# A change to a kernel

A Trainium2 kernel in raw Bass. Each change is traced through the code before it is run; then its result is given, and at the end why.

## The inputs

From the reference program:

~~~python
D_MODEL = 1024
BATCH = 1
SEQ = 2048
DEPTH = 2
EPS = 1e-6
GLA_HEADS = 4
GLA_DK = 64
GLA_DV = 128
GLA_GATE_RANK = 16
GLA_TAU = 16.0
GLA_CHUNK = 64
GLA_WIDTH = GLA_HEADS * GLA_DV
MLA_HEADS = 4
MLA_Q_RANK = 256
MLA_KV_RANK = 128
MLA_NOPE = 128
MLA_ROPE = 64
MLA_V = 128
MLA_QBLOCK = 128
MLA_WIDTH = MLA_HEADS * MLA_V
ROPE_THETA = 10000.0
SG_GROUPS = 8
SG_WIDTH = 2 * D_MODEL
SG_CHUNK = 128
N_EVEN = (DEPTH + 1) // 2
N_ODD = DEPTH // 2
EVEN_SPLITS = (GLA_HEADS * GLA_DK, GLA_HEADS * GLA_DK, GLA_WIDTH, GLA_GATE_RANK, GLA_GATE_RANK, GLA_WIDTH,
               MLA_Q_RANK, MLA_KV_RANK, MLA_ROPE, MLA_WIDTH)
EVEN_IN = sum(EVEN_SPLITS)
ODD_IN = 3 * SG_WIDTH
kernel_name = "hybrid_gla_mla_gmlp_encoder"
_drawn_inputs = setup_inputs
def setup_inputs(seed: int = 0) -> dict:
    key = jax.random.key(seed)
    ks = jax.random.split(key, 32)
    nrm = lambda k, shape, s: jax.random.normal(k, shape, jnp.float32) * s
    gain = lambda k, shape: 1.0 + nrm(k, shape, 0.02)
    D = D_MODEL
    x = nrm(ks[0], (BATCH, SEQ, D), 1.0)
    c = nrm(ks[1], (BATCH, D), 1.0)
    positions = jnp.arange(SEQ, dtype=jnp.int32)[None, :] + jax.random.randint(ks[2], (BATCH, 1), 0, 1024, jnp.int32)
    return {
        "x": x,
        "c": c,
        "positions": positions,
        "w_mod": nrm(ks[3], (DEPTH, D, 3 * D), 0.5 * D ** -0.5),
        "b_mod": nrm(ks[4], (DEPTH, 3 * D), 0.1),
        "g_pre": gain(ks[5], (DEPTH, D)),
        "g_post": gain(ks[6], (DEPTH, D)),
        "w_in_e": nrm(ks[7], (N_EVEN, D, EVEN_IN), D ** -0.5),
        "gla_w_gate_f": nrm(ks[8], (N_EVEN, GLA_GATE_RANK, GLA_HEADS * GLA_DK), GLA_GATE_RANK ** -0.5),
        "gla_b_gate_f": nrm(ks[9], (N_EVEN, GLA_HEADS * GLA_DK), 0.5),
        "gla_w_gate_b": nrm(ks[10], (N_EVEN, GLA_GATE_RANK, GLA_HEADS * GLA_DK), GLA_GATE_RANK ** -0.5),
        "gla_b_gate_b": nrm(ks[11], (N_EVEN, GLA_HEADS * GLA_DK), 0.5),
        "gla_g_norm": gain(ks[12], (N_EVEN, GLA_DV)),
        "mla_g_q": gain(ks[13], (N_EVEN, MLA_Q_RANK)),
        "mla_w_uq": nrm(ks[14], (N_EVEN, MLA_Q_RANK, MLA_HEADS * (MLA_NOPE + MLA_ROPE)), MLA_Q_RANK ** -0.5),
        "mla_g_kv": gain(ks[15], (N_EVEN, MLA_KV_RANK)),
        "mla_w_ukv": nrm(ks[16], (N_EVEN, MLA_KV_RANK, MLA_HEADS * (MLA_NOPE + MLA_V)), MLA_KV_RANK ** -0.5),
        "w_out_e": nrm(ks[17], (N_EVEN, GLA_WIDTH + MLA_WIDTH, D), (GLA_WIDTH + MLA_WIDTH) ** -0.5),
        "w_in_o": nrm(ks[18], (N_ODD, D, ODD_IN), D ** -0.5),
        "sg_g_norm": gain(ks[19], (N_ODD, SG_WIDTH)),
        "sg_b_norm": nrm(ks[20], (N_ODD, SG_WIDTH), 0.02),
        "sg_w_s": nrm(ks[21], (N_ODD, SG_GROUPS, SG_CHUNK, SG_CHUNK), SG_CHUNK ** -0.5),
        "sg_b_s": 1.0 + nrm(ks[22], (N_ODD, SG_GROUPS, SG_CHUNK), 0.1),
        "w_out_o": nrm(ks[23], (N_ODD, SG_WIDTH, D), SG_WIDTH ** -0.5),
    }
def setup_inputs(seed=0):
    import zlib
    import numpy as np
    out = dict(_drawn_inputs(seed))
    spreads = {}
    factors = {'g_pre': 3.381,
     'g_post': 6.079,
     'gla_g_norm': 8.0,
     'mla_g_q': 8.0,
     'mla_g_kv': 8.0,
     'sg_g_norm': 8.0,
     'sg_b_norm': 8.0,
     'sg_b_s': 2.708}
    for name, (base, spread) in spreads.items():
        noise = np.random.default_rng([zlib.crc32(name.encode()), seed]).standard_normal(out[name].shape)
        drawn = base * np.exp(spread * noise) if base else spread * noise
        out[name] = __import__('jax').numpy.asarray(drawn.astype(out[name].dtype))
    for name, factor in factors.items():
        out[name] = (out[name] * factor).astype(out[name].dtype)
    return out
~~~

## The kernel

This version passes the check below. Parts that the changes do not touch are left out, as marked.

~~~python
from contextlib import ExitStack
import numpy as np
import concourse.bass as bass
from concourse import mybir
F32 = mybir.dt.float32
F32R = mybir.dt.float32r
I32 = mybir.dt.int32
ALU = mybir.AluOpType
ACT = mybir.ActivationFunctionType
AX = mybir.AxisListType.X
ds = bass.ds
P = 128
D = 1024
S = 2048
KD = D // P
NT = S // P
NB = S // 512
EPS = 1e-6
TAU = 16.0
GH, DK, DV, RANK = 4, 64, 128, 16
MH, NOPE, ROPE, MV = 4, 128, 64, 128
# ... lines 22 to 31 left out
T_GA, T_GK, T_GQ, T_GV, T_CQ, T_CKV, T_GZ, T_MZ = 0, 1, 2, 5, 9, 11, 12, 16
O_RKR = 2 * RANK
N_TILES = 20
# ... lines 35 to 39 left out
def emit(nc, a, out):
    def scratch(name, shape):
        return nc.dram_tensor(name, shape, F32, kind="Internal").ap()
    projT = scratch("projT", (N_TILES, P, S))
    cumT = scratch("cumT", (4, P, S))
# ... lines 45 to 47 left out
    gla_vs = scratch("gla_vs", (NT, P, GH * DV + 2 * DV))
    gla_a = scratch("gla_a", (NT, P, GH, P))
    sg_v = scratch("sg_v", (S, SGW))
    sgT = scratch("sgT", (CT, P, S))
    with ExitStack() as ctx:
        def sem(name):
            return ctx.enter_context(nc.semaphore(name))
        def at(name, off, shape, dt=F32):
            return nc.alloc_sbuf_tensor_at(name, shape, dt, offset=off)
        K = 1024
        base = (nc.sbuf_base + 63) // 64 * 64
        ident = at("ident", base, [P, P])
        ones = at("ones", base + 512, [P, P])
# ... lines 61 to 72 left out
        X0 = H0 + 128 * K
# ... lines 74 to 90 left out
        PS = ctx.enter_context(nc.psum_tensor("PS", [P, 8, 512], F32))
# ... lines 92 to 187 left out
        def norm_act(act, m):
# ... lines 189 to 191 left out
            if k % 2 == 0:
# ... lines 193 to 197 left out
                act.activation(hTh[:, k, b], PS[:, h_bank(m), :], ACT.Identity, bias=mod_b[:, l, k:k + 1],
                               scale=mod_a[:, l, k:k + 1]).then_inc(s_hh, 1)
# ... lines 200 to 255 left out
        s_wlo = sem("s_wlo")
        s_pb = sem("s_pb")
        s_pev = sem("s_pev")
# ... lines 259 to 278 left out
        NBLK = 4 * N_TILES
# ... lines 280 to 371 left out
        gtots = at("gtots", X0 + 69 * K + 320, [P, 4, NT])
# ... lines 373 to 379 left out
        s_gm = sem("s_gm")
# ... lines 381 to 386 left out
        NG = 8
# ... lines 388 to 430 left out
        def gates_dve(dve, i):
            bank = 2 + 2 * (i % 2)
# ... lines 433 to 472 left out
        s_lk = [sem("s_lk%d" % s) for s in range(4)]
# ... lines 474 to 478 left out
        s_mm = sem("s_mm")
        s_ma = sem("s_ma")
        s_mb = sem("s_mb")
        s_las = [sem("s_las0"), sem("s_las1")]
        NU = 2 * NT
        def level_fe(sp, t, p):
            s, tok = t % 2 * 2 + p, slice(t * P, (t + 1) * P)
# ... lines 486 to 493 left out
        def level_kq(sp, t, p):
            s, tok = t % 2 * 2 + p, slice(t * P, (t + 1) * P)
# ... lines 496 to 501 left out
        def level_store(sp, y):
            t, p = y // 2, y % 2
            sp.wait_ge(s_ma, 5 * y + 5)
            sp.wait_ge(s_mb, y + 1)
            sp.dma_start(gla_a[t, :, 2 * p:2 * p + 2, :], l_att[:, p, :, :]).then_inc(s_las[p], 16)
# ... lines 507 to 535 left out
        def level_pe(pe, y):
            t, p = y // 2, y % 2
            pe.wait_ge(s_mq, y + 1)
            if t:
                pe.wait_ge(s_mm, y - 1)
                pe.wait_ge(s_mb, y - 1)
            pe.sem_inc(s_mlb, 1)
            for l in range(NLV + 1):
                o = (l - 1) % (NLV + 1) * HB
                for b in range(2):
                    mine = slice(HB * b, HB * b + HB)
                    its = slice(HB * (1 - b), HB * (2 - b)) if l == 0 else mine
                    for h in range(2):
                        r = slice(DK * h, DK * h + DK)
                        kk = xa[r, p, 0, l, mine] if l < NLV else l_kq[r, t % 2 * 2 + p, 0, mine]
                        qq = xa[r, p, 1, l, its] if l < NLV else l_kq[r, t % 2 * 2 + p, 1, its]
                        mm = pe.matmul(PS[mine, 2 + 2 * p + h, o:o + HB], kk, qq, start=True, stop=True)
            mm.then_inc(s_mlv, 1)
        def level_sums(dve, y):
            t, p = y // 2, y % 2
            x = tmp_l[:, :, :]
            dve.wait_ge(s_mlv, y + 1)
            if y:
                dve.wait_ge(s_ma, 5 * y)
            dve.tensor_tensor(x, PS[:, 2 + 2 * p:4 + 2 * p, 0:NLV * HB], gmask[:, :].unsqueeze(1).broadcast_to([P, 2, NLV * HB]),
                              ALU.mult).then_inc(s_mm, 1)
            dve.wait_ge(s_mm, y + 1)
            dve.tensor_tensor(x[:, :, 0:3 * HB], x[:, :, 0:3 * HB], x[:, :, 3 * HB:6 * HB], ALU.add).then_inc(s_ma, 1)
            dve.wait_ge(s_ma, 5 * y + 1)
            dve.tensor_tensor(x[:, :, 0:HB], x[:, :, 0:HB], x[:, :, HB:2 * HB], ALU.add).then_inc(s_ma, 1)
            dve.tensor_tensor(x[:, :, 2 * HB:3 * HB], x[:, :, 2 * HB:3 * HB], x[:, :, 6 * HB:7 * HB], ALU.add).then_inc(s_ma, 1)
            dve.wait_ge(s_ma, 5 * y + 3)
            if t:
                dve.wait_ge(s_las[p], 16 * t)
            for b in range(2):
                mine = slice(HB * b, HB * b + HB)
                dve.tensor_tensor(l_att[mine, p, :, mine], x[mine, :, 0:HB], x[mine, :, 2 * HB:3 * HB], ALU.add).then_inc(s_ma, 1)
        def level_across(act, y):
            t, p = y // 2, y % 2
            act.wait_ge(s_mm, y + 1)
            if t:
                act.wait_ge(s_las[p], 16 * t)
            for b in range(2):
                mine = slice(HB * b, HB * b + HB)
                op = act.activation(l_att[mine, p, :, HB * (1 - b):HB * (2 - b)], PS[mine, 2 + 2 * p:4 + 2 * p, NLV * HB:4 * P],
                                    ACT.Copy)
            op.then_inc(s_mb, 1)
# ... lines 583 to 596 left out
        s_bvs = sem("s_bvs")
        s_bss = [sem("s_bss0"), sem("s_bss1")]
# ... lines 599 to 643 left out
        def back_state(dve, n):
# ... lines 645 to 648 left out
            for p in range(2):
                dve.scalar_tensor_tensor(st[:, 1 - n % 2, p, :], st[:, n % 2, p, :], gtot[:, 2 + p, NT - 1 - n:NT - n],
                                         PS[:, 6, (2 + p) * DV:(3 + p) * DV], ALU.mult, ALU.add).then_inc(s_bs, 1)
# ... lines 652 to 662 left out
        def back_contribution(pe, n):
# ... lines 664 to 667 left out
            for h in range(GH):
                r = slice(DK * (h % 2), DK * (h % 2) + DK)
                mm = pe.matmul(PS[r, 6, (2 + h // 2) * DV:(3 + h // 2) * DV], kfT[:, h * DK:(h + 1) * DK],
                               vv[:, h * DV:(h + 1) * DV], start=True, stop=True)
            mm.then_inc(s_bc, 1)
        Y_BACK = NU - NT
        def proj_sp(sp):
# ... lines 675 to 688 left out
            for y in range(NU):
                j, n = 16 + 2 * y, y - Y_BACK
                if y and y % 2 == 0 and j // 4 + 2 < N_TILES:
# ... lines 692 to 698 stand in the diff
                if y == 0:
                    for tp in ((0, 1), (1, 0)):
# ... lines 701 to 708 left out
                if y >= 3:
                    level_store(sp, y - 3)
                if y + 3 < NU:
# ... lines 712 to 715 left out
        def proj_act(act):
# ... lines 717 to 720 left out
            for y in range(NU):
                j, n = 16 + 2 * y, y - Y_BACK
                proj_evict(act, j)
                level_exp(act, y)
                if n >= 0:
# ... lines 726 to 738 stand in the diff
                gates_dve(dve, i)
            for y in range(NU):
# ... lines 741 to 748 left out
                if y >= 2:
                    level_sums(dve, y - 2)
                if n == -2:
                    back_start(dve)
# ... lines 753 to 763 stand in the diff
                gates_pe(pe, i)
            for y in range(NU):
# ... lines 766 to 769 left out
                proj_block(pe, j + 1)
                if n >= 0 and n + 1 < NT:
# ... lines 772 to 795 stand in the diff
        krh = at("krh", M0 + 95 * K, [P, S], F32R)
        krs = at("krs", M0 + 95 * K, [P, S])
# ... lines 798 to 801 left out
        cq32 = at("cq32", M0 + 127 * K, [P, 2, S])
        cql = at("cql", M0 + 127 * K, [P, 2, S], F32R)
        cqh = at("cqh", M0 + 143 * K, [P, 2, S], F32R)
        wq = at("wq", M0 + 79 * K, [P, 2, D])
# ... lines 806 to 808 left out
        cosb = at("cosb", M0 + 171 * K, [P, 2, 512])
        sinb = at("sinb", M0 + 175 * K, [P, 2, 512])
        turns = at("turns", M0 + 179 * K, [P, 512])
# ... lines 812 to 821 stand in the diff
        s_ang = sem("s_ang")
        s_sin, E_sin = s_gl, 2 * NG
# ... lines 824 to 826 left out
        s_pw = sem("s_pw")
# ... lines 828 to 830 left out
        s_psq = sem("s_psq")
# ... lines 832 to 843 left out
        s_ml = [sem("s_ml%d" % s) for s in range(4)]
        s_msx = sem("s_msx")
        s_mqf = sem("s_mqf")
        s_mkf = sem("s_mkf")
        s_mkt = sem("s_mkt")
        s_mkT = sem("s_mkT")
# ... lines 850 to 856 left out
        s_mor = sem("s_mor")
        s_mog = sem("s_mog")
# ... lines 859 to 865 stand in the diff
        Q_ORD = {n: o for o, n in enumerate(Q_COL)}
        NOPE_USE, ROT_USE, SWAP_USE = (1, 3, 6, 9), (4, 7), (5, 8)
        LAT_USES = {1: ((0,), (1,)), 2: ((2, 3), (4,)), 3: ((5,), (6, 7)), 4: ((8,), (9,))}
        N_ANG = 11
# ... lines 870 to 874 left out
        def lat_load(sp, tb):
            if tb >= 2:
                sp.wait_ge(s_pl[tb % 2], 32)
            sp.dma_start(cq32[:, :, blk(tb)], projT[T_CQ:T_CQ + 2, :, blk(tb)].rearrange("n p c -> p n c")).then_inc(s_pl[tb % 2], 16)
            sp.dma_start(ck32[:, blk(tb)], projT[T_CKV, :, blk(tb)]).then_inc(s_pl[tb % 2], 16)
# ... lines 880 to 891 stand in the diff
                    src = O_RKR + ROPE // 2 * ((half + r) % 2)
                    sp.dma_start(dst[half * 32:half * 32 + 32, :], projT[T_GA, src:src + 32, :]).then_inc(s_krl, 16)
# ... lines 894 to 904 left out
        def lat_sp(sp, t):
            if t in POS_AT:
                pos_load(sp, POS_AT[t])
# ... lines 908 to 914 left out
        def lat_weights_act(act):
            act.wait_ge(s_rot, 48)
            act.wait_ge(s_pw, 16)
            for k in range(2):
                act.activation(wqh[:, k, :], wq[:, k, :], ACT.Identity, bias=zero[:, 0:1], scale=mcol[:, 3 + k:4 + k]).then_inc(s_pwh, 1)
        def lat_weights_dve(dve):
            dve.wait_ge(s_rot, 48)
            for k in range(2):
                dve.wait_ge(s_pwh, k + 1)
                dve.scalar_tensor_tensor(wql[:, k, :], wq[:, k, :], mcol[:, 3 + k:4 + k], wqh[:, k, :].bitcast(F32),
                                         ALU.mult, ALU.subtract).then_inc(s_pwl, 1)
        def lat_act(act, t):
            tb, ph = t // 4, t % 4
            if ph == 0 and 1 <= tb:
                act.wait_ge(s_krd, E_krd + 4 * (tb - 1) + 3)
                act.activation(krh[:, blk(tb - 1)], kr32[:, blk(tb - 1)], ACT.Copy).then_inc(s_ph, 1)
            if t == 0:
                lat_weights_act(act)
            if ph == 0 and tb < NB:
# ... lines 934 to 949 stand in the diff
                act.wait_ge(s_pn, tb + 1)
                act.activation(ckh[:, blk(tb)], ck32[:, blk(tb)], ACT.Copy).then_inc(s_ph, 1)
            if t == 5:
                act.wait_ge(s_pkv, E_pkv + 16)
                act.activation(wkh[:, :, :], wkv[:, :, 0:NOPE], ACT.Copy).then_inc(s_pwh, 1)
        def lat_evict(act, t):
            if 2 <= t:
# ... lines 957 to 961 left out
                act.activation(nst[:, m % 2, :], PS[:, l_bank(n), :], ACT.Copy).then_inc(s_qa, 1)
        def lat_dve(dve, t):
# ... lines 964 to 966 left out
            if ph == 0 and 1 <= tb:
                b = blk(tb - 1)
                dve.wait_ge(s_ph, 3 * tb)
                dve.tensor_tensor(krl[:, b], kr32[:, b], krh[:, b].bitcast(F32), ALU.subtract).then_inc(s_krd, 1)
            if ph == 0 and tb < NB:
                b = blk(tb)
                dve.wait_ge(s_ph, 3 * tb + 1)
                dve.wait_ge(s_psq, 2 * tb + 2)
                dve.tensor_tensor(cql[:, :, b], cq32[:, :, b], cqh[:, :, b].bitcast(F32), ALU.subtract).then_inc(s_plo, 1)
            if ph == 1 and tb < NB:
                r = slice(4 * tb, 4 * tb + 4)
                dve.wait_ge(s_pss, tb + 1)
                dve.tensor_scalar(rq2[:, 0, r], PS[:, l_bank(0), 0:4], 1.0 / QR / SM_SCALE ** 2, EPS / SM_SCALE ** 2, ALU.mult,
                                  ALU.add).then_inc(s_pr, 1)
                dve.tensor_scalar(rq2[:, 1, r], PS[:, l_bank(0), 4:8], 1.0 / KVR, EPS, ALU.mult, ALU.add).then_inc(s_pr, 1)
# ... lines 982 to 985 left out
            if ph == 3 and tb < NB:
# ... lines 987 to 989 left out
                dve.wait_ge(s_sin, E_sin + 3 * tb + 3)
                dve.tensor_tensor(kr32[:, b], kr32[:, b], cosb[:, tb % 2, :], ALU.mult).then_inc(s_krd, 1)
                dve.tensor_tensor(krs[:, b], krs[:, b], sinb[:, tb % 2, :], ALU.mult).then_inc(s_krd, 1)
                dve.wait_ge(s_krd, E_krd + 4 * tb + 2)
                dve.tensor_tensor(kr32[:, b], kr32[:, b], krs[:, b], ALU.add).then_inc(s_krd, 1)
                dve.wait_ge(s_ph, 3 * tb + 2)
                dve.tensor_tensor(ckl[:, b], ck32[:, b], ckh[:, b].bitcast(F32), ALU.subtract).then_inc(s_plo, 1)
# ... lines 997 to 999 left out
            if 1 <= t <= NT:
                tb, ph = lat_phase(t)
                r = ph - 3
                if r >= 0:
# ... lines 1004 to 1007 left out
                    elif tb:
                        dve.wait_ge(s_qd, 6 * tb)
                    dve.tensor_tensor(rsw[:, r, :], PS[:, l_bank(n), :], sinb[:, tb % 2, :], ALU.mult).then_inc(s_qd, 1)
                    dve.wait_ge(s_qd, 6 * tb + 3 * r + 2)
                    dve.tensor_tensor(rst[:, r, :], rst[:, r, :], rsw[:, r, :], ALU.add).then_inc(s_qd, 1)
                if 0 <= r + 1 < 2:
# ... lines 1014 to 1017 left out
                    dve.wait_ge(s_sin, E_sin + 3 * tb + 3)
                    dve.tensor_tensor(rst[:, r, :], PS[:, l_bank(n), :], cosb[:, tb % 2, :], ALU.mult).then_inc(s_qd, 1)
        def lat_angle(pool, tb, k):
            magic = float(np.float32(1.5 * 2 ** 23))
            c1 = 6.28125
# ... lines 1023 to 1055 stand in the diff
                        lat_angle(pool, tb, k)
            if t % 4 == 1 and t // 4 < NB:
# ... lines 1058 to 1061 left out
        def lat_pe(pe, t, part):
# ... lines 1063 to 1065 left out
            for n in LAT_USES[ph][part]:
                bank = PS[:, l_bank(n), :]
                if n == 0 and tb:
                    pe.wait_ge(s_qd, 6 * tb - 1)
                elif n in (1, 3, 5, 8):
                    pe.wait_ge(s_qa, 4 * tb + (1, 3, 5, 8).index(n))
                elif n == 2:
                    pe.wait_ge(s_pr, 2 * tb + 2)
                elif n == 4:
                    pe.wait_ge(s_pn, tb + 1)
                elif n in (6, 7, 9):
                    pe.wait_ge(s_qd, 6 * tb + {6: 1, 7: 2, 9: 4}[n])
                if n == 0:
                    pe.wait_ge(s_psq, 2 * tb + 2)
# ... lines 1080 to 1087 stand in the diff
                    for u in range(4):
                        mm = pe.matmul(bank[:, u * P:(u + 1) * P], rq2[:, 1, 4 * tb + u:4 * tb + u + 1].broadcast_to([P, P]),
                                       ident[:, :], start=True, stop=True)
                    mm.then_inc(s_prb, 1)
                else:
# ... lines 1093 to 1096 left out
                    c = slice(Q_COL[n] * P, (Q_COL[n] + 1) * P)
                    for k in range(2):
                        pe.matmul(bank, wqh[:, k, c], cqh[:, k, blk(tb)], start=(k == 0), stop=False)
                        pe.matmul(bank, wqh[:, k, c], cql[:, k, blk(tb)], start=False, stop=False)
                        mm = pe.matmul(bank, wql[:, k, c], cqh[:, k, blk(tb)], start=False, stop=(k == 1))
                    mm.then_inc(s_qp, 1)
        def o_bank(t):
# ... lines 1104 to 1149 stand in the diff
            load_z(2)
# ... lines 1151 to 1156 stand in the diff
                if t >= 2:
                    store(t - 2)
                    if t + 2 < NT:
# ... lines 1160 to 1182 stand in the diff
                    act.wait_ge(s_mss, t)
                act.activation(osq[:, :], PS[:, o_bank(t), :], ACT.Square).then_inc(s_mos, 1)
            def rstd(t):
                act.wait_ge(s_mrb, t + 1)
# ... lines 1187 to 1209 stand in the diff
                s = t % 4
                dve.wait_ge(s_msx, t * 5 + 5)
                if t >= 2:
# ... lines 1213 to 1221 stand in the diff
                    dve.wait_ge(s_mo, t)
                    dve.wait_ge(s_ms, 2 * t)
                for p in range(2):
                    dve.scalar_tensor_tensor(m_st[:, 1 - t % 2, p, :], m_st[:, t % 2, p, :], gtot[:, p, t:t + 1],
                                             PS[:, 7, p * DV:(p + 1) * DV], ALU.mult, ALU.add).then_inc(s_ms, 1)
            def mean(t):
# ... lines 1228 to 1230 left out
                dve.tensor_scalar(ocol[:, t % 2, :], PS[:, n_bank(t), 0:GH], 1.0 / (DK * DV), EPS, ALU.mult, ALU.add
                                  ).then_inc(s_mrr, 1)
            def normed(t):
                dve.wait_ge(s_mor, t + 1)
                if t >= 2:
                    dve.wait_ge(s_mst[t % 2], 16 * (t // 2))
# ... lines 1237 to 1242 stand in the diff
                if t + 1 < NT:
                    q_states(t + 1)
# ... lines 1245 to 1249 left out
        def main_pool(pool):
            def k_state(t):
# ... lines 1252 to 1265 stand in the diff
                    rstd(t - 1)
                if t + 1 < NT:
                    k_state(t + 1)
                if t >= 2:
# ... lines 1270 to 1279 stand in the diff
                pe.wait_ge(s_mkf, t + 1)
                if t:
                    pe.wait_ge(s_mkT, t)
                for p in range(2):
                    mm = pe.transpose(PS[:, 6, p * P:(p + 1) * P], m_kf[:, t % 2, p, :], ident[:, :])
# ... lines 1285 to 1314 stand in the diff
            def spread(t):
                pe.wait_ge(s_mrr, 2 * t + 2)
                for h in range(GH):
                    mm = pe.matmul(PS[:, n_bank(t), h * P:(h + 1) * P], ocol[:, t % 2, h:h + 1].broadcast_to([P, P]), ident[:, :],
# ... lines 1319 to 1324 stand in the diff
                lat_pe(pe, t, 0)
                if t:
# ... lines 1327 to 1329 left out
                if t + 1 < NT:
                    turn(t + 1)
# ... lines 1332 to 1356 left out
        def piece_pe(pe, h, n, bank):
# ... lines 1358 to 1363 left out
            else:
                for t in range(4):
                    tok, o = slice((4 * n - 16 + t) * P, (4 * n - 15 + t) * P), PS[:, bank, t * P:(t + 1) * P]
# ... lines 1367 to 1436 left out
        def attn_pe(pe):
# ... lines 1438 to 1448 left out
            def turn(N, u, c):
# ... lines 1450 to 1463 left out
            def values(h, I, c):
# ... lines 1465 to 1468 left out
                for k in range(4 * c, 4 * c + 4):
                    o, tok = PS[:, 6, 0:2 * P], slice(k * P, (k + 1) * P)
# ... lines 1471 to 1474 left out
            def step(h, i, fill):
                I = i + h * NP_
                first = isinstance(i, int) and i == 0
                for u in range(2):
                    N = i * 2 + (h * NT + u)
# ... lines 1480 to 1533 left out
        def attn_act(act):
            def exps(N, i, u, b):
# ... lines 1536 to 1538 left out
                act.activation(pb_[:, u, blk(b)], PS[:, b, :], ACT.Exp, bias=nm[:, u:u + 1],
                               scale=rq2[:, 0, ds(i * 2 + u, 1)], accum_out=rs4[:, u, b:b + 1]).then_inc(s_exp, 1)
# ... lines 1541 to 1545 left out
            def step(h, i, fill):
                I = i + h * NP_
                for u in range(2):
                    N = i * 2 + (h * NT + u)
# ... lines 1550 to 1586 left out
        def attn_dve(dve):
# ... lines 1588 to 1616 left out
            def step(h, i, fill):
                I = i + h * NP_
                for u in range(2):
                    N = i * 2 + (h * NT + u)
# ... lines 1621 to 1760 left out
        def out_sp(sp, l, out, between=None, before=None, after=None):
# ... lines 1762 to 1812 left out
        def out_act(act, l, between=None, after=None):
# ... lines 1814 to 1829 left out
            def squares(t, i, u, bank=None):
# ... lines 1831 to 1834 left out
                act.activation(o["y"][:, u, :], PS[:, b:b + 2, :].rearrange("p b f -> p (b f)"), ACT.Square,
                               scale=D ** -0.5, accum_out=ossq[:, u:u + 1]).then_inc(s_osq, 1)
# ... lines 1837 to 1909 left out
        def out_pe(pe, l):
# ... lines 1911 to 1913 left out
            for k in range(OK[l]):
# ... lines 1915 to 1917 left out
                for t in range(O_G):
                    tok = slice(t * P, (t + 1) * P)
# ... lines 1920 to 1930 left out
            def tile(t, u):
# ... lines 1932 to 1937 left out
                for k in range(OK[l]):
                    for half in range(2):
                        o, c = PS[:, 4 * u + half, :], slice(half * 512, half * 512 + 512)
# ... lines 1941 to 1960 left out
        s_vlo = sem("s_vlo")
        s_vk = sem("s_vk")
        s_vp = sem("s_vp")
        s_vev = sem("s_vev")
        s_vbn = sem("s_vbn")
        s_vst, E_vst = s_lk, 8 * NT
        s_vs = sem("s_vs")
        def v_load(sp, n):
            if isinstance(n, int) and n == 0:
                sp.wait_ge(s_mod, 8)
# ... lines 1971 to 1973 left out
        def v_sp(sp):
            def store(n, t):
                sp.wait_ge(s_vev, n * NT + t + 3)
                sp.dma_start(sg_v[t * P:(t + 1) * P, ds(n * 512, 512)], vev[:, t % 4, :]).then_inc(s_vst[t % 4], 16)
# ... lines 1978 to 1998 left out
        def v_act_split(act, n):
            act.wait_ge(s_vr, n * 16 + 16)
            for k in range(KD):
                act.wait_ge(s_vk, n * KD + k + 1)
                act.activation(vsh[:, k, :], vsr[:, k, :], ACT.Copy).then_inc(s_vhi, 1)
        def v_act(act):
            def evac(n, t):
                act.wait_ge(s_vp, n * NT + t + 1)
                act.wait_ge(s_vbn, n * NT + t + 1)
                act.wait_ge(s_vst[t % 4], n * 64 + E_vst + 16 * (t // 4) + 1)
# ... lines 2009 to 2072 left out
        def v_pe(pe):
            def tile(n, t):
                pe.wait_ge(s_vev, n * NT + t + 1)
                tok, o = slice(t * P, (t + 1) * P), PS[:, t % 2, :]
# ... lines 2077 to 2315 left out
def lay_out(x, c, positions, w_mod, b_mod, g_pre, g_post, w_in_e, gla_w_gate_f, gla_b_gate_f,
# ... lines 2317 to 2337 left out
    wq = np.concatenate([(qo + r(NOPE)).ravel(), (qo + rp).ravel(), (qo + np.roll(rp, ROPE // 2)).ravel()])
# ... lines 2339 to 2341 left out
    cst = np.concatenate([np.eye(P, dtype=f)] + [m.astype(f) for m in masks] +
                         [np.tile(inv, 4)[:, None], np.where(r(P) % ROPE < ROPE // 2, -1, 1).astype(f)[:, None],
# ... lines 2344 to 2350 left out
        "wq": c_(tile(mla_w_uq[0], wq).reshape(P, 2, D)), "wkv": c_(mla_w_ukv[0].reshape(P, MH, NOPE + MV)),
# ... lines 2352 to 2370 left out
~~~

## The check

Each version is built for the chip and then run in the instruction-level simulator with its race detector on. The run must end, and the outputs must be finite and agree with the reference within bounds. A version can fail by a data race, a semaphore race, a deadlock, NaN or inf, wrong values, a read of memory that it has not written, or a refusal by the build. The simulator fills memory that was never written with NaN and refuses most reads of bytes that still belong to an earlier tile. The race detector takes semaphore waits and drains, with what follows from them, as order. Queue order serves between TensorE's matmuls and transposes, except in the row-tile case below; on another engine it does not order a compute instruction's write after an earlier compute instruction's read, whatever the distance. It also counts as data races, when nothing orders them, two engines on one PSUM bank and 32-partition quadrant, reads included; two matmuls from different row tiles of one tiling mode into one bank and quadrant; and two Pool instructions in which different Q7 cores both read or both write the same 16 partitions, the cores being counted from each operand's start partition. A wait on an engine's compute instruction covers its earlier compute instructions. Most reads of SBUF or PSUM bytes last written under another tensor's name are refused, padding included.

## Change 1, to the kernel above

~~~diff
--- before.py
+++ after.py
@@ -692,7 +692,19 @@
                     proj_load(sp, j // 4 + 2)
                 if n >= 0:
                     back_store_s(sp, n)
+                if y == NU - 3:
+                    sp.wait_ge(s_wlo, N_TILES)
+                    lat_consts(sp)
+                    pos_load(sp, 0)
+                if y == NU - 1:
+                    sp.wait_ge(s_pb, 8 + NBLK - 2)
+                    for t in range(2):
+                        main_fk(sp, t)
                 proj_store(sp, j)
+                if y == NU - 1:
+                    for t in range(2):
+                        main_att(sp, t)
+                    main_vs(sp, 1)
                 if n == -1:
                     back_load(sp, 0)
                     back_decay(sp, 0)
@@ -726,13 +738,14 @@
                     if n + 1 < NT:
                         back_factors(act, n + 1)
                     back_values(act, n)
+                if y == NU - 1:
+                    for t in range(2):
+                        main_factors(act, t)
                 proj_evict(act, j + 1)
                 if n == -1:
                     back_factors(act, 0)
                 if y >= 2:
                     level_across(act, y - 2)
-            for y in range(NU - 2, NU):
-                level_across(act, y)
         def proj_dve(dve):
             gates_dve_start(dve)
             for i in range(NG):
@@ -753,11 +766,14 @@
                 if n >= -1 and n + 1 < NT:
                     back_weighted(dve, n + 1)
             level_products(dve, NU - 1)
-            for y in range(NU - 2, NU):
-                level_sums(dve, y)
         def proj_pool(pool):
             for g in range(2, N_TILES):
                 proj_split(pool, g)
+            for k in range(N_ANG):
+                lat_angle(pool, 0, k)
+            pool.wait_ge(s_pb, 8 + NBLK - 2)
+            for p in range(2):
+                pool.memset(qf[p][:, :, :, :], 0.0).then_inc(s_gm, 1)
         def proj_pe(pe):
             for i in range(NG):
                 proj_block(pe, 8 + i)
@@ -772,24 +788,23 @@
                     back_contribution(pe, n)
                 if y:
                     level_pe(pe, y - 1)
-            level_pe(pe, NU - 1)
         M0 = H0
-        G2 = M0 + 6 * K
-        m_kq = at("m_kq", G2, [P, 4, 2, 2, P])
-        m_fe = at("m_fe", G2 + 8 * K, [P, 4, 2, 2, P])
-        m_vs = at("m_vs", G2 + 16 * K, [P, 4, GH * DV + 2 * DV])
-        attT = at("attT", G2 + 28 * K, [P, 4, GH, P])
-        m_z = at("m_z", G2 + 36 * K, [P, 4, GH, P])
-        m_x = at("m_x", G2 + 44 * K, [P, 2, 3, 2, P])
-        m_kf = at("m_kf", G2 + 50 * K, [P, 2, 2, P])
-        m_kT = at("m_kT", G2 + 52 * K, [P, 2, 2 * P])
-        m_st = at("m_st", G2 + 54 * K, [P, 2, 2, DV])
-        qf = at("qf", G2 + 56 * K, [P, 2, 2, GH, P])
-        osq = at("osq", G2 + 64 * K, [P, GH * P])
-        orr = at("orr", G2 + 66 * K, [P, GH * P])
-        og = at("og", G2 + 68 * K, [P, 2, GH, P])
+        m_fe = [at("m_fe%d" % s, M0 + 8 * s * K, [P, 2, 2, P]) for s in range(4)]
+        m_kq = [at("m_kq%d" % s, M0 + (8 * s + 2) * K, [P, 2, 2, P]) for s in range(4)]
+        attT = [at("attT%d" % s, M0 + (8 * s + 4) * K, [P, GH, P]) for s in range(4)]
+        m_z = [at("m_z%d" % s, M0 + o * K, [P, GH, P]) for s, o in enumerate((6, 14, 38, 51))]
+        m_vs = [at("m_vs%d" % s, M0 + (32 + 8 * s) * K, [P, GH * DV + 2 * DV]) for s in range(4)]
+        m_x = [at("m_x%d" % p, M0 + (35 + 8 * p) * K, [P, 3, 2, P]) for p in range(2)]
+        osq = at("osq", M0 + 22 * K, [P, GH * P])
+        orr = at("orr", M0 + 46 * K, [P, GH * P])
+        m_kf = at("m_kf", M0 + 30 * K, [P, 2, 2, P])
+        m_st = at("m_st", M0 + 53 * K, [P, 2, 2, DV])
+        m_kT = [at("m_kT%d" % p, M0 + (55 + 8 * p) * K, [P, 2 * P]) for p in range(2)]
+        og = at("og", M0 + 59 * K, [P, 2, GH, P])
+        qf = [at("qf%d" % p, M0 + (64 + 8 * p) * K, [P, 2, GH, P]) for p in range(2)]
         ocol = at("ocol", M0 + 196 * K + 160, [P, 2, GH])
-        sq3 = at("sq3", M0, [P, 3, 512])
+        sqq = at("sqq", M0 + 68 * K, [P, 2, 512])
+        sqk = at("sqk", M0 + 76 * K, [P, 512])
         ckh = at("ckh", M0 + 79 * K, [P, S], F32R)
         ckl = at("ckl", M0 + 87 * K, [P, S], F32R)
         ck32 = at("ck32", M0 + 87 * K, [P, S])
@@ -812,10 +827,14 @@
         mturn = at("mturn", M0 + 181 * K, [P, 512])
         absb = at("absb", M0 + 183 * K, [P, 512])
         posi = at("posi", M0 + 185 * K, [P, 512], I32)
+        pos0 = at("pos0", M0 + 145 * K, [P, 512], I32)
+        ang0 = at("ang0", M0 + 145 * K, [P, 512])
+        turns0 = at("turns0", M0 + 147 * K, [P, 512])
+        mturn0 = at("mturn0", M0 + 149 * K, [P, 512])
         wkv = at("wkv", M0 + 188 * K, [P, MH, NOPE + MV])
         wkh = at("wkh", M0 + 192 * K, [P, MH, NOPE], F32R)
         wkl = at("wkl", M0 + 194 * K, [P, MH, NOPE], F32R)
-        mcol = at("mcol", M0 + 196 * K, [P, 8])
+        mcol = at("mcol", X0 + 69 * K + 576, [P, 8])
         rq2 = at("rq2", M0 + 196 * K + 32, [P, 2, NT])
         s_rot = sem("s_rot")
         s_pos, E_pos = s_gc, 80
@@ -859,7 +878,7 @@
         s_mgz = sem("s_mgz")
         s_mst = [sem("s_mst0"), sem("s_mst1")]
         s_mzl, E_mzl = s_ll, 16 * NT
-        M_LOADS = 4
+        s_mla, E_mla = s_lk, 16 * NT // 2
         def blk(tb):
             return slice(tb * 512, (tb + 1) * 512)
         Q_COL = {1: 0, 3: 1, 4: 4, 5: 6, 6: 2, 7: 5, 8: 7, 9: 3}
@@ -880,12 +899,11 @@
         def pos_load(sp, tb):
             if tb:
                 sp.wait_ge(s_ang, N_ANG * (tb - 1) + 1)
-            sp.dma_start(posi[:, :], a["pos"][:, blk(tb)].broadcast_to([P, 512])).then_inc(s_pos, 16)
+            sp.dma_start((posi if tb else pos0)[:, :], a["pos"][:, blk(tb)].broadcast_to([P, 512])).then_inc(s_pos, 16)
         def lat_consts(sp):
             sp.dma_start(mcol[:, 0:3], a["cst"][:, C_INVF:C_N]).then_inc(s_rot, 16)
             sp.dma_start(mcol[:, 3:5], a["gq"]).then_inc(s_rot, 16)
             sp.dma_start(mcol[:, 5:6], a["gkv"]).then_inc(s_rot, 16)
-            sp.dma_start(wq[:, :, :], a["wq"]).then_inc(s_pw, 16)
         def rope_keys(sp):
             for dst, r in ((kr32, 0), (krs, 1)):
                 for half in range(4):
@@ -934,16 +952,17 @@
                 act.wait_ge(s_pl[tb % 2], 32 * (tb // 2 + 1))
                 if tb:
                     act.wait_ge(s_pss, tb)
-                act.activation(sq3[:, 0:2, :], cq32[:, :, blk(tb)], ACT.Square).then_inc(s_psq, 1)
-                act.activation(sq3[:, 2, :], ck32[:, blk(tb)], ACT.Square).then_inc(s_psq, 1)
+                act.activation(sqq[:, :, :], cq32[:, :, blk(tb)], ACT.Square).then_inc(s_psq, 1)
+                act.activation(sqk[:, :], ck32[:, blk(tb)], ACT.Square).then_inc(s_psq, 1)
                 act.activation(cqh[:, :, blk(tb)], cq32[:, :, blk(tb)], ACT.Copy).then_inc(s_ph, 1)
             if tb < NB and ph == (1 if tb else 2):
                 act.wait_ge(s_ang, N_ANG * (tb + 1))
                 if tb >= 2:
                     act.wait_ge(s_qd, 6 * (tb - 1))
                     act.wait_ge(s_krd, E_krd + 4 * (tb - 1))
-                act.activation(sinb[:, tb % 2, :], cosb[:, tb % 2, :], ACT.Sin, scale=mcol[:, 1:2]).then_inc(s_sin, 1)
-                act.activation(absb[:, :], cosb[:, tb % 2, :], ACT.Abs).then_inc(s_sin, 1)
+                ang = cosb[:, tb % 2, :] if tb else ang0[:, :]
+                act.activation(sinb[:, tb % 2, :], ang, ACT.Sin, scale=mcol[:, 1:2]).then_inc(s_sin, 1)
+                act.activation(absb[:, :], ang, ACT.Abs).then_inc(s_sin, 1)
                 act.wait_ge(s_sin, E_sin + 3 * tb + 2)
                 act.activation(cosb[:, tb % 2, :], absb[:, :], ACT.Sin, bias=mcol[:, 2:3], scale=-1.0).then_inc(s_sin, 1)
             if ph == 3 and tb < NB:
@@ -1023,33 +1042,30 @@
             c2 = float(np.float32(np.round((2 * np.pi - c1) * 2 ** 20) / 2 ** 20))
             c3 = float(np.float32(2 * np.pi - c1 - c2))
             lim = float(np.nextafter(np.float32(np.pi), np.float32(0)))
-            ang = cosb[:, tb % 2, :]
+            ang, turn, mturned = (cosb[:, tb % 2, :], turns, mturn) if tb else (ang0[:, :], turns0, mturn0)
             if k == 0:
                 pool.wait_ge(s_pos, E_pos + 16 * (tb + 1))
                 if tb >= 2:
                     pool.wait_ge(s_qd, 6 * (tb - 1))
                     pool.wait_ge(s_krd, E_krd + 4 * (tb - 2) + 2)
-                pool.tensor_copy(ang, posi[:, :]).then_inc(s_ang, 1)
+                pool.tensor_copy(ang, (posi if tb else pos0)[:, :]).then_inc(s_ang, 1)
                 return
             pool.wait_ge(s_ang, N_ANG * tb + k)
             if k == 1:
                 pool.wait_ge(s_rot, 48)
                 pool.tensor_tensor(ang, ang, mcol[:, 0:1].broadcast_to([P, 512]), ALU.mult).then_inc(s_ang, 1)
             elif k == 2:
-                pool.tensor_scalar(turns[:, :], ang, float(1 / (2 * np.pi)), magic, ALU.mult, ALU.add).then_inc(s_ang, 1)
+                pool.tensor_scalar(turn[:, :], ang, float(1 / (2 * np.pi)), magic, ALU.mult, ALU.add).then_inc(s_ang, 1)
             elif k == 3:
-                pool.tensor_scalar(turns[:, :], turns[:, :], -magic, None, ALU.add).then_inc(s_ang, 1)
+                pool.tensor_scalar(turn[:, :], turn[:, :], -magic, None, ALU.add).then_inc(s_ang, 1)
             elif k == N_ANG - 1:
                 pool.tensor_scalar(ang, ang, lim, -lim, ALU.min, ALU.max).then_inc(s_ang, 1)
             elif k % 2 == 0:
-                pool.tensor_scalar(mturn[:, :], turns[:, :], -(c1, c2, c3)[k // 2 - 2], None, ALU.mult).then_inc(s_ang, 1)
+                pool.tensor_scalar(mturned[:, :], turn[:, :], -(c1, c2, c3)[k // 2 - 2], None, ALU.mult).then_inc(s_ang, 1)
             else:
-                pool.tensor_tensor(ang, ang, mturn[:, :], ALU.add).then_inc(s_ang, 1)
+                pool.tensor_tensor(ang, ang, mturned[:, :], ALU.add).then_inc(s_ang, 1)
         def lat_pool(pool, t):
-            if t < 2:
-                for k in range(6 * t, min(6 * t + 6, N_ANG)):
-                    lat_angle(pool, 0, k)
-            else:
+            if t >= 2:
                 tb, part = (t + 2) // 4, (t + 2) % 4
                 if tb < NB and part < 3:
                     for k in range(4 * part, min(4 * part + 4, N_ANG)):
@@ -1080,8 +1096,8 @@
                     for u in range(4):
                         tok = slice(u * P, (u + 1) * P)
                         for k in range(2):
-                            pe.matmul(bank[:, u:u + 1], sq3[:, k, tok], ones[:, 0:1], start=(k == 0), stop=(k == 1))
-                        mm = pe.matmul(bank[:, 4 + u:5 + u], sq3[:, 2, tok], ones[:, 0:1], start=True, stop=True)
+                            pe.matmul(bank[:, u:u + 1], sqq[:, k, tok], ones[:, 0:1], start=(k == 0), stop=(k == 1))
+                        mm = pe.matmul(bank[:, 4 + u:5 + u], sqk[:, tok], ones[:, 0:1], start=True, stop=True)
                     mm.then_inc(s_pss, 1)
                 elif n == 2:
                     pe.wait_ge(s_pk, tb + 1)
@@ -1104,46 +1120,59 @@
             return t % 2
         def n_bank(t):
             return 2 + t % 2
+        def main_fk(sp, t):
+            s, tok = t % 4, slice(t * P, (t + 1) * P)
+            sp.dma_start(m_fe[s].rearrange("p d h c -> p (d h) c"), cumT[0:4, :, tok].rearrange("n p c -> p n c")
+                         ).then_inc(s_ml[s], 16)
+            sp.dma_start(m_kq[s].rearrange("p h w c -> p (h w) c"), projT[T_GK:T_GK + 4, :, tok].rearrange("n p c -> p n c")
+                         ).then_inc(s_ml[s], 16)
+        def main_att(sp, t):
+            for u in range(2):
+                sp.wait_ge(s_las[u], 16 * (t + 1))
+            sp.dma_start(attT[t % 4][:, :, :], gla_a[t, :, :, :]).then_inc(s_mla[t % 4], 16)
+        def main_vs(sp, t):
+            sp.wait_ge(s_bvs, 16 * (NT - t))
+            sp.wait_ge(s_bss[(NT - 1 - t) % 2], 16 * ((NT - 1 - t) // 2 + 1))
+            sp.dma_start(m_vs[t % 4][:, :], gla_vs[t, :, :]).then_inc(s_mla[t % 4], 16)
+        def main_factors(act, t):
+            s, p = t % 4, t % 2
+            act.wait_ge(s_ml[s], 32 * (t // 4 + 1))
+            if t >= 2:
+                act.wait_ge(s_mqf, 2 * (t - 1))
+                act.wait_ge(s_mkf, t - 1)
+            act.activation(m_x[p][:, 0, :, :], m_fe[s][:, 0], ACT.Exp, scale=1.0 / TAU).then_inc(s_msx, 1)
+            for h in range(2):
+                act.activation(m_x[p][:, 1, h, :], m_fe[s][:, 1, h, :], ACT.Exp, bias=gtots[:, 2 + h, t:t + 1],
+                               scale=-1.0 / TAU).then_inc(s_msx, 1)
+                act.activation(m_x[p][:, 2, h, :], m_fe[s][:, 0, h, :], ACT.Exp, bias=gtots[:, h, t:t + 1],
+                               scale=-1.0 / TAU).then_inc(s_msx, 1)
         def main_sp(sp):
             def load(t):
-                s, tok = t % 4, slice(t * P, (t + 1) * P)
                 if t >= 4:
                     sp.wait_ge(s_mo, t - 3)
                     sp.wait_ge(s_mc, t - 3)
-                sp.dma_start(m_fe[:, s].rearrange("p d h c -> p (d h) c"), cumT[0:4, :, tok].rearrange("n p c -> p n c")
-                             ).then_inc(s_ml[s], 16)
-                sp.dma_start(m_kq[:, s].rearrange("p h w c -> p (h w) c"), projT[T_GK:T_GK + 4, :, tok].rearrange("n p c -> p n c")
-                             ).then_inc(s_ml[s], 16)
-                sp.dma_start(m_vs[:, s, :], gla_vs[t, :, :]).then_inc(s_ml[s], 16)
-                sp.wait_ge(s_las[0], 16 * (t + 1))
-                sp.wait_ge(s_las[1], 16 * (t + 1))
-                sp.dma_start(attT[:, s, :, :], gla_a[t, :, :, :]).then_inc(s_ml[s], 16)
+                main_fk(sp, t)
+                main_vs(sp, t)
+                main_att(sp, t)
             def load_z(t):
                 if t >= 4:
                     sp.wait_ge(s_mgz, t - 3)
-                sp.dma_start(m_z[:, t % 4, :, :], projT[T_GZ:T_GZ + 4, :, t * P:(t + 1) * P].rearrange("h p c -> p h c")
+                sp.dma_start(m_z[t % 4][:, :, :], projT[T_GZ:T_GZ + 4, :, t * P:(t + 1) * P].rearrange("h p c -> p h c")
                              ).then_inc(s_mzl[t % 4], 16)
             def store(t):
                 sp.wait_ge(s_mgz, t + 1)
                 sp.dma_start(mixT[0:GH, :, t * P:(t + 1) * P].rearrange("h p c -> p h c"), og[:, t % 2, :, :]
                              ).then_inc(s_mst[t % 2], 16)
-            sp.wait_ge(s_pb, 8 + NBLK)
-            sp.wait_ge(s_bvs, 16 * NT)
-            for u in range(2):
-                sp.wait_ge(s_bss[u], 8 * NT)
-            load(0)
-            lat_consts(sp)
-            load(1)
+            main_vs(sp, 0)
+            level_store(sp, NU - 3)
+            sp.dma_start(wq[:, :, :], a["wq"]).then_inc(s_pw, 16)
             lat_load(sp, 0)
-            for y in range(NU - 3, NU):
-                level_store(sp, y)
+            level_store(sp, NU - 2)
             for j in (NBLK - 2, NBLK - 1):
                 stored(sp, j)
-            for u in range(2):
-                sp.wait_ge(s_las[u], 16 * NT)
-            pos_load(sp, 0)
             load_z(0)
             load(2)
+            level_store(sp, NU - 1)
             load_z(1)
             rope_keys(sp)
             load(3)
@@ -1151,6 +1180,8 @@
             load_z(3)
             lat_load(sp, 1)
             sp.dma_start(wkv[:, :, :], a["wkv"]).then_inc(s_pkv, 16)
+            for u in range(2):
+                sp.wait_ge(s_las[u], 16 * NT)
             for t in range(NT + 2):
                 if t + 4 < NT:
                     load(t + 4)
@@ -1160,23 +1191,11 @@
                         load_z(t + 2)
                 lat_sp(sp, t)
         def main_act(act):
-            def factors(t):
-                s, p = t % 4, t % 2
-                act.wait_ge(s_ml[s], 16 * M_LOADS * (t // 4 + 1))
-                if t >= 2:
-                    act.wait_ge(s_mqf, 2 * (t - 1))
-                    act.wait_ge(s_mkf, t - 1)
-                act.activation(m_x[:, p, 0, :, :], m_fe[:, s, 0], ACT.Exp, scale=1.0 / TAU).then_inc(s_msx, 1)
-                for h in range(2):
-                    act.activation(m_x[:, p, 1, h, :], m_fe[:, s, 1, h, :], ACT.Exp, bias=gtots[:, 2 + h, t:t + 1],
-                                   scale=-1.0 / TAU).then_inc(s_msx, 1)
-                    act.activation(m_x[:, p, 2, h, :], m_fe[:, s, 0, h, :], ACT.Exp, bias=gtots[:, h, t:t + 1],
-                                   scale=-1.0 / TAU).then_inc(s_msx, 1)
             def turned(t):
                 act.wait_ge(s_mkt, t + 1)
                 if t >= 2:
                     act.wait_ge(s_mc, t - 1)
-                act.activation(m_kT[:, t % 2, :], PS[:, 6, 0:2 * P], ACT.Copy).then_inc(s_mkT, 1)
+                act.activation(m_kT[t % 2][:, :], PS[:, 6, 0:2 * P], ACT.Copy).then_inc(s_mkT, 1)
             def squares(t):
                 act.wait_ge(s_mo, t + 1)
                 if t:
@@ -1187,23 +1206,23 @@
                 if t:
                     act.wait_ge(s_mog, t)
                 act.activation(orr[:, :], PS[:, n_bank(t), :], ACT.Copy).then_inc(s_mor, 1)
-            factors(0)
             for t in range(NT + 2):
                 if t < NT:
                     turned(t)
+                if t == 0:
+                    for y in range(NU - 2, NU):
+                        level_across(act, y)
                 lat_evict(act, t)
                 if t >= 2:
                     rstd(t - 2)
                 if 1 <= t <= NT:
                     squares(t - 1)
-                if t + 1 < NT:
-                    factors(t + 1)
+                if t and t + 1 < NT:
+                    main_factors(act, t + 1)
                 lat_act(act, t)
         def main_dve(dve):
             dve.wait_ge(s_pb, 8 + NBLK)
             dve.memset(m_st[:, 0, :, :], 0.0).then_inc(s_gm, 1)
-            dve.memset(m_st[:, 1, :, :], 0.0).then_inc(s_gm, 1)
-            dve.memset(qf[:, :, :, :, :], 0.0).then_inc(s_gm, 1)
             dve.tensor_scalar(ggn[:, :], ggn[:, :], float(DK) ** -0.5, None, ALU.mult).then_inc(s_gm, 1)
             dve.wait_ge(s_gm, 8)
             def q_states(t):
@@ -1213,9 +1232,9 @@
                     dve.wait_ge(s_mo, t - 1)
                 for e in range(2):
                     r = slice(DK * e, DK * e + DK)
-                    dve.tensor_tensor(qf[r, t % 2, :, e:GH:2, :],
-                                      m_kq[r, s, :, 1].unsqueeze(1).broadcast_to([DK, 2, 2, P]),
-                                      m_x[r, t % 2, 0:2], ALU.mult).then_inc(s_mqf, 1)
+                    dve.tensor_tensor(qf[t % 2][r, :, e:GH:2, :],
+                                      m_kq[s][r, :, 1].unsqueeze(1).broadcast_to([DK, 2, 2, P]),
+                                      m_x[t % 2][r, 0:2], ALU.mult).then_inc(s_mqf, 1)
             def state(t):
                 dve.wait_ge(s_mc, t + 1)
                 if t:
@@ -1237,6 +1256,8 @@
                 dve.scalar_tensor_tensor(og[:, t % 2, :, :].rearrange("p h c -> p (h c)"), PS[:, o_bank(t), :], ggn[:, 0:1],
                                          orr[:, :], ALU.mult, ALU.mult).then_inc(s_mog, 1)
             q_states(0)
+            for y in range(NU - 2, NU):
+                level_sums(dve, y)
             for t in range(NT + 2):
                 if t >= 2:
                     normed(t - 2)
@@ -1252,14 +1273,14 @@
                 pool.wait_ge(s_msx, t * 5 + 5)
                 if t >= 2:
                     pool.wait_ge(s_mkt, t - 1)
-                pool.tensor_tensor(m_kf[:, t % 2, :, :], m_kq[:, t % 4, :, 0], m_x[:, t % 2, 2, :, :], ALU.mult).then_inc(s_mkf, 1)
+                pool.tensor_tensor(m_kf[:, t % 2, :, :], m_kq[t % 4][:, :, 0], m_x[t % 2][:, 2, :, :], ALU.mult).then_inc(s_mkf, 1)
             def rstd(t):
                 pool.wait_ge(s_mrr, 2 * t + 1)
                 pool.tensor_tensor(ocol[:, t % 2, :], ocol[:, t % 2, :], negh[:, 0:GH], ALU.pow).then_inc(s_mrr, 1)
             def gated(t):
                 pool.wait_ge(s_mog, t + 1)
                 pool.wait_ge(s_mzl[t % 4], E_mzl + 16 * (t // 4 + 1))
-                pool.tensor_tensor(og[:, t % 2, :, :], og[:, t % 2, :, :], m_z[:, t % 4, :, :], ALU.mult).then_inc(s_mgz, 1)
+                pool.tensor_tensor(og[:, t % 2, :, :], og[:, t % 2, :, :], m_z[t % 4][:, :, :], ALU.mult).then_inc(s_mgz, 1)
             k_state(0)
             for t in range(NT + 2):
                 if 1 <= t <= NT:
@@ -1270,10 +1291,6 @@
                     gated(t - 2)
                 lat_pool(pool, t)
         def main_pe(pe):
-            pe.wait_ge(s_gm, 8)
-            pe.wait_ge(s_mm, NU - 1)
-            pe.wait_ge(s_mb, NU - 1)
-            pe.wait_ge(s_pev, NBLK)
             pe.wait_ge(s_bkT, NT)
             pe.wait_ge(s_bv, NT)
             def turn(t):
@@ -1285,30 +1302,37 @@
                 mm.then_inc(s_mkt, 1)
             def contribution(t):
                 pe.wait_ge(s_mkT, t + 1)
+                pe.wait_ge(s_mla[t % 4], E_mla + 32 * (t // 4 + 1))
                 if t:
                     pe.wait_ge(s_ms, 2 * t)
                 for h in range(GH):
                     r = slice(DK * (h % 2), DK * (h % 2) + DK)
-                    mm = pe.matmul(PS[r, 7, h // 2 * DV:(h // 2 + 1) * DV], m_kT[:, t % 2, h * DK:(h + 1) * DK],
-                                   m_vs[:, t % 4, h * DV:(h + 1) * DV], start=True, stop=True)
+                    mm = pe.matmul(PS[r, 7, h // 2 * DV:(h // 2 + 1) * DV], m_kT[t % 2][:, h * DK:(h + 1) * DK],
+                                   m_vs[t % 4][:, h * DV:(h + 1) * DV], start=True, stop=True)
                 mm.then_inc(s_mc, 1)
             def outputs(t):
                 s = t % 4
                 pe.wait_ge(s_mqf, 2 * t + 2)
                 if t:
                     pe.wait_ge(s_ms, 2 * t)
+                else:
+                    pe.wait_ge(s_gm, 8)
+                    pe.wait_ge(s_pev, NBLK)
                 if t >= 2:
                     pe.wait_ge(s_mog, t - 1)
                 for h in range(GH):
                     o = PS[:, o_bank(t), h * P:(h + 1) * P]
-                    pe.matmul(o, m_vs[:, s, h * DV:(h + 1) * DV], attT[:, s, h, :], start=True, stop=False)
-                    pe.matmul(o, m_st[:, t % 2, h // 2, :], qf[:, t % 2, 0, h, :], start=False, stop=False)
-                    mm = pe.matmul(o, m_vs[:, s, (GH + h // 2) * DV:(GH + 1 + h // 2) * DV], qf[:, t % 2, 1, h, :], start=False, stop=True)
+                    pe.matmul(o, m_vs[s][:, h * DV:(h + 1) * DV], attT[s][:, h, :], start=True, stop=False)
+                    pe.matmul(o, m_st[:, t % 2, h // 2, :], qf[t % 2][:, 0, h, :], start=False, stop=False)
+                    mm = pe.matmul(o, m_vs[s][:, (GH + h // 2) * DV:(GH + 1 + h // 2) * DV], qf[t % 2][:, 1, h, :], start=False, stop=True)
                 mm.then_inc(s_mo, 1)
             def sums(t):
                 pe.wait_ge(s_mos, t + 1)
                 if t >= 2:
                     pe.wait_ge(s_mor, t - 1)
+                elif t == 0:
+                    pe.wait_ge(s_mm, NU)
+                    pe.wait_ge(s_mb, NU)
                 for h in range(GH):
                     mm = pe.matmul(PS[:, n_bank(t), h:h + 1], osq[:, h * P:(h + 1) * P], ones[:, 0:1], start=True, stop=True)
                 mm.then_inc(s_mss, 1)
@@ -1319,6 +1343,7 @@
                                    start=True, stop=True)
                 mm.then_inc(s_mrb, 1)
             turn(0)
+            level_pe(pe, NU - 1)
             for t in range(NT + 1):
                 if t < NT:
                     contribution(t)
~~~

### Trace

1. The hunks, in order.
   - proj_sp: at y=29 `lat_consts`, `pos_load(0)`; at y=31 `main_fk`, `main_att`, `main_vs(1)`.
   - proj_act, proj_dve, proj_pe: `main_factors(0,1)` at y=31; the last level steps move into the main phase.
   - proj_pool: `lat_angle(0, k)` and two qf memsets (s_gm).
   - Layout: m_fe, m_kq, attT, m_z, m_vs, m_x, m_kT, qf become per-slot tensors interleaved over the old h region; sq3 splits into sqq and sqk; pos0, ang0, turns0, mturn0 are new; mcol moves.
   - Semaphores: M_LOADS goes; `s_mla, E_mla = s_lk, 16 * NT // 2` arrives; s_ml now gets 32 per tile.
   - main_sp/act/dve/pool/pe: loads, waits and names follow; several front waits are dropped.

2. Space at M0 in KiB. m_fe and m_kq take 8s..8s+4, attT 8s+4..8s+6, m_z 6, 14, 38, 51 (2 each), m_vs 32+8s..35+8s, m_x 35-38 and 43-46, orr 46-48, osq 22-24, m_kf 30-32, m_st 53-55, m_kT 55-56 and 63-64, og 59-63, qf 64-68 and 72-76, sqq 68-72, sqk 76-78. No two overlap. mcol starts where gtots (4*16*4 = 256 bytes from +320) ends, at +576.

3. Does an early write hit h while PE still reads it? An h row of 2048 fp32 is 8 KiB, so token block b lies at 2b..2b+2 of each 8. With j%4 as the block, blocks 78 and 79 read b=2 and b=3. `sp.wait_ge(s_pb, 8 + NBLK - 2)` leaves 0-4 of each 8 free: main_fk fits there, and so do qf0, qf1 and m_vs1. m_x0 (3-6 of its 8) needs block 78; main_factors follows `proj_evict(act, j)` for j=78, which should carry that wait, though its body is left out. attT0 at 4-6 also needs block 78; it follows `proj_store(sp, j)`, whose body is left out. If that call stores 78 the order holds; the point stays unproved and is not decided here.

4. wq at 79-87 covers b=3 of h and is loaded before `stored`. It follows `level_store(sp, NU - 3)`, which waits s_mb >= 30. That increment comes from level_across(29), behind proj_evict(79) on ACT. With the eviction waiting for its block, PE has finished; lat_load(0) is covered the same way.

5. s_gm: the old code raised m_st twice, qf and ggn, four in all. Now Pool raises two, m_st one and ggn one; `wait_ge(s_gm, 8)` still counts out. m_st slot 1 loses its memset, but `m_st[:, 1 - t % 2, ...]` at t=0 writes it before outputs(1) reads it.

6. turn(0) writes bank 6 without the old s_mm and s_mb waits. Can DVE's back_state still be reading it? turn waits s_mkf, from Pool after s_msx, from ACT after main_fk's loads, which SP issued after back_store_s(15). That store must wait for the state written by back_state(14); its body is left out, but the chain closes if it does.

7. Banks of the last level steps. level_pe(31) writes banks 4 and 5 behind s_mm >= 30 and s_mb >= 30. sums(0) waits s_mm and s_mb at NU. lat_pe at t=1 comes before that, but its n=0 waits s_psq >= 2, which ACT raises in lat_act(0), after level_across(30) and (31). level_across(31) itself waits s_mm >= 32, so DVE's PSUM reads are done too.

8. Deadlock? main_fk precedes proj_store on SP, so main_factors, which stands before proj_evict(79), gets its data. q_states(0) needs s_msx 5, raised in proj_act; turn(0) precedes level_pe(31), and turned(0) precedes the late level_across. outputs(0) needs attT0 and m_vs0; both are issued. No cycle shows.

9. ang0/pos0 at 145-147 lie inside cqh (143-159). cqh block 1, k=0 is 145-147 and is written in lat_act(4). The reads of ang0 by Sin and Abs at t=2 are followed by `act.wait_ge(s_sin, E_sin + 3 * tb + 2)`, so that write is ordered.

10. s_ml against its waits: main_fk gives two DMAs, 32 per use; main_factors waits `32 * (t // 4 + 1)`. s_mla: att and vs give 32 per tile; PE waits `E_mla + 32 * (t // 4 + 1)`: 160 at t=0, 256 at t=12. With E_mla = 128 this matches eight level loads of 16 per slot (t%2 and p select four slots, NU=32).

11. s_lk is therefore reused, so who uses it later? The gMLP phase has `s_vst, E_vst = s_lk, 8 * NT`, that is 128, and no hunk alters it. Before the change s_lk[s] ended the main phase at 128. Now slot s also gets tiles t = s, s+4, s+8, s+12, each 32: 128 more, so it stands at 256.

12. The printed users: `act.wait_ge(s_vst[t % 4], n * 64 + E_vst + 16 * (t // 4) + 1)` guards vev[:, t % 4, :] against the earlier store, `sp.dma_start(sg_v[...], vev[:, t % 4, :]).then_inc(s_vst[t % 4], 16)`. The +1 is a disagreement: at n=0, t=0 it asks 129 with no store made. The passing code must supply a credit of one in left-out lines, as s_vev also carries credits (store waits t+3 for tile t). So the old base was 129, and the wait meant all earlier stores of the slot.

13. By hand with the new base, 256 plus the credit. At n=0, t=4 the wait is 128+16+1 = 145, already true at 257 with store(0,0) not begun or in flight; the value needed is 273. At n=0, t=12 it asks 177, also true. At n=1, t=0 it asks 193; at n=2, t=0 it asks 257, true with no store of the slot landed. The wait lags by 128, eight stores of a slot. ACT's write to vev slot 0 for t=4 is thus not ordered after the DMA's read for t=0.

14. Could another printed line order it? The DMA's completion is signalled only on s_vst. PE's s_vev wait and s_vbn order ACT and the other engines, not the store's read. The Trainium skill's DMA page ("DMA: Bandwidth & Descriptors") has the full semaphore count as the sign that data has landed, and queue order gives none. The s_lk increments of the main phase are long complete, so at n=0, t=4 the wait is met by stale counts rather than by competing ones; the conflict is on vev's bytes.

15. Weighing: the stale E_vst is reached on every schedule, and the unordered pair is ACT's vev write against the store's SBUF read. attT against block 78 (step 3) is only possible and would be the same kind. Any wrong value in sg_v would come behind the race. The forecast is a data race on vev in the gMLP phase.

Verdict before the run: it fails with a data race (chance of passing: 7 in 100).

### Result

The version failed with a data race.

~~~text
RaceCondition: Single-core race (core 0)
WRITE(m_kf_123) without proper synchronization with prior op READ(hTh_59) which is PE instruction #3184, but this WRITE is only synchronized with PE instructions through #3172.
Prior Instruction I-13203 :  PE Matmult out=[dt.float32@PS_set+512:[[4096, 128], [1, 512]]] in=[dt.float32r@hTh_59_set+7680:[[16384, 128], [1, 512]], dt.float32r@wlo0_64_set+1408:[[2048, 128], [1, 128]]] start_tensor_calc=False stop_tensor_calc=False tile_size=(128, 128) tile_position=(0, 0) 
Current Instruction I-2530 :  PL TensorTensor wait:S[s_msx]>=5 out=[dt.float32@m_kf_123_set:[[512, 128], [1, 256]]] in=[dt.float32@m_kq0_103_set:[[512, 128], [256, 2], [1, 128]], dt.float32@m_x0_119_set+512:[[768, 128], [1, 256]]] op=AluOpType.mult  update:S[s_mkf]++1
  Fil
~~~

## Trying a fix

The message names Pool's write of m_kf, waiting only on s_msx >= 5, against PE matmul #3184, which reads hTh at element 7680; order reaches only PE #3172. An h row has 2048 elements, so 7680 is row 3, block 3: KiB 30 to 32, exactly where the change put m_kf. The main_factors calls now run before proj_evict of block 79, so s_msx reaches 5 while block 79 still reads h. Step 3 omitted m_kf. Pool must wait for s_pb at 8 + NBLK; placed before k_state(0), this leaves the earlier factors and qf memsets alone. The message's tail is cut. A second slip, found in steps 10 to 13, is mended too: s_lk gains 128 per slot, so E_vst must be 256, or 16 * NT.

~~~diff
--- before.py
+++ after.py
@@ -1282,4 +1282,5 @@
                 pool.wait_ge(s_mzl[t % 4], E_mzl + 16 * (t // 4 + 1))
                 pool.tensor_tensor(og[:, t % 2, :, :], og[:, t % 2, :, :], m_z[t % 4][:, :, :], ALU.mult).then_inc(s_mgz, 1)
+            pool.wait_ge(s_pb, 8 + NBLK)
             k_state(0)
             for t in range(NT + 2):
@@ -1989,5 +1990,5 @@
         s_vev = sem("s_vev")
         s_vbn = sem("s_vbn")
-        s_vst, E_vst = s_lk, 8 * NT
+        s_vst, E_vst = s_lk, 16 * NT
         s_vs = sem("s_vs")
         def v_load(sp, n):
~~~

PE issues block 79 before turn(0), so the new Pool wait can be met without k_state and closes no cycle. It orders m_kf after every h read. E_vst at 256 restores the old distance between stores and vev writes. The risk lies in left-out lines: a later use of s_ml, which now ends at 128 instead of 256, another use of s_lk, or attT0 against block 78. A pass is somewhat more likely than not. Chance of passing: 66 in 100.

The patched version passed the check.

The run confirms that the patched version passes in the simulator; it was not run on a chip. The wait cures the m_kf overlap and gives up only `k_state(0)` and `k_state(1)` running beside block 79; both write m_kf, whose two slots lie at 30-31 and 31-32, in block 3 of h. Raising the last `pool.wait_ge` in proj_pool to 8 + NBLK would serve too, but would hold back the qf memsets. The `E_vst` hunk was not run alone, so its need is recounted, not proven. The forecast's doubts about s_ml and s_lk concerned left-out lines.

## Why change 1 failed

The rule comes from the check: when one engine writes bytes that another engine reads earlier, semaphore waits or drains, with what follows from them, must order the write after that read. A wait that shows most blocks done covers only those blocks. Before the change, `load(0)` stood behind `sp.wait_ge(s_pb, 8 + NBLK)`, so all that followed from its data came after the last h read. The Trainium skill's architecture page calls unsynced concurrent access to the same memory a real hazard, so a chip could compute block 79 from overwritten h.

The trace in hindsight. The forecast of a data race was right, but its place was wrong: step 15 names "ACT's vev write against the store's SBUF read". Step 3 had the layout, with b=3 still being read by block 79, yet it tested only some buffers, although step 2 lists "m_kf 30-32". Step 8 even placed `main_factors` before `proj_evict(79)`.

Steps 10 to 13 find a second fault by count: s_lk ends at 128 + 128 = 256 while `E_vst` stayed at 128. The patched version has `16 * NT`; no run showed this fault alone.

Steps 3, 6 and 12 rest on left-out bodies or an assumed credit. The attT doubt in step 3 is settled for the simulator: attT and the order of its loads are unchanged in the patched version, which passed.

To carry over. When buffers are laid over a region that another engine still reads and a front wait is loosened, test every buffer's byte range, including those written by a later engine in the chain, against the last reads its own wait chain covers. When a semaphore is reused, recount every later base on it.
